# A change to a kernel

A Trainium2 kernel in raw Bass. Each change is traced through the code before it is run; then its result is given, and at the end why.

## The inputs

From the reference program:

~~~python
D_MODEL = 2048
BATCH = 1
SEQ = 256
DEPTH = 1
DEC_BATCH = 8
DEC_SEQ = 8
PAST_LEN = 256
PAGE_SIZE = 128
N_HEADS = 16
HEAD_DIM = D_MODEL // N_HEADS
KV_HEADS = 4
Q_PER_KV = N_HEADS // KV_HEADS
IDX_HEADS = 16
IDX_DIM = 64
TOPK_MAX = 256
Q_BLOCK = 64
N_BUCKETS = 32
MAX_DISTANCE = 128
HG_EXPAND = 128
HG_HEADS = D_MODEL // HG_EXPAND
HG_DK = HG_EXPAND
HG_DV = D_MODEL // HG_HEADS
HG_CHUNK = 32
MEM_LEN = 256
X_HEADS = 4
X_HEAD_DIM = D_MODEL // X_HEADS
D_FF = 11 * D_MODEL // 4
CONV_W = 3
EPS = 1e-6
A_WIDTH = N_HEADS * HEAD_DIM
KV_WIDTH = KV_HEADS * HEAD_DIM
B_WIDTH = HG_HEADS * HG_DV
HG_KWIDTH = HG_HEADS * HG_DK
MERGE_WIDTH = A_WIDTH
MIX_SIZES = (A_WIDTH, KV_WIDTH, KV_WIDTH, IDX_HEADS * IDX_DIM, IDX_HEADS, IDX_DIM,
             HG_KWIDTH, HG_KWIDTH, B_WIDTH, B_WIDTH, MERGE_WIDTH, MERGE_WIDTH)
MIX_WIDTH = sum(MIX_SIZES)
kernel_name = 'hybrid_dsa_hgrn2_memxattn_convffn_step'
~~~

The reference program's inputs, by name, type and shape:

~~~text
x_prompt: float32 [1, 256, 2048]
x_sample: float32 [8, 8, 2048]
mem_prompt: float32 [1, 256, 2048]
cache_k: float32 [1, 20, 128, 4, 128]
cache_v: float32 [1, 20, 128, 4, 128]
cache_idx_k: float32 [1, 20, 128, 64]
cache_mem_k: float32 [1, 8, 256, 4, 512]
cache_mem_v: float32 [1, 8, 256, 4, 512]
state_hgrn: float32 [1, 8, 16, 128, 128]
state_conv: float32 [1, 8, 2, 5632]
page_table: int32 [8, 2]
rel_bias: float32 [32, 16]
hg_lb: float32 [2, 2048]
g_pre_mix: float32 [1, 2048]
w_in: float32 [1, 2048, 16464]
hg_norm: float32 [1, 2048]
w_out: float32 [1, 2048, 2048]
g_post_mix: float32 [1, 2048]
g_pre_x: float32 [1, 2048]
g_mem: float32 [1, 2048]
w_xq: float32 [1, 2048, 2048]
w_xk: float32 [1, 2048, 2048]
w_xv: float32 [1, 2048, 2048]
w_xo: float32 [1, 2048, 2048]
g_post_x: float32 [1, 2048]
g_pre_ffn: float32 [1, 2048]
w_up: float32 [1, 2048, 11264]
conv_w: float32 [1, 3, 5632]
conv_b: float32 [1, 5632]
w_down: float32 [1, 5632, 2048]
g_post_ffn: float32 [1, 2048]
~~~

## The kernel

This version passes the check below. Parts that the changes do not touch are left out, as marked.

~~~python
import math
from contextlib import ExitStack
import numpy as np
# ... lines 4 to 9 stand in the diff
AX = mybir.AxisListType
P = 128
D = 2048
KD = D // P
SEQ = 256
DB, DT = 8, 8
NS = DB * DT
T = SEQ + NS
# ... lines 18 to 27 left out
NB, NHG = 32, 16
XH, XD = 4, 4
FF = 5632
FT = FF // P
LV = 7
# ... lines 33 to 38 stand in the diff
O_HQ, O_HF, O_HI, O_HG, O_GA, O_GB = 4176, 6224, 8272, 10320, 12368, 14416
DIST0 = PAST + DT - 1
# ... lines 41 to 51 left out
CONST = {}
# ... lines 53 to 56 left out
    CONST[_name] = (_at, _cols)
# ... lines 58 to 97 left out
class Steps:
    def __init__(self, eng, sem):
        self.eng, self.sem, self.base, self.n = eng, sem, 0, 0
    def did(self, ins):
        ins.then_inc(self.sem, 1)
        self.n += 1
    def sync(self):
        self.eng.wait_ge(self.sem, self.base + self.n)
    def then(self, ins):
        self.did(ins)
        self.sync()
    def enter(self, it, per):
        self.start, self.per = self.base + self.n, per
        self.base, self.n = self.start + it * per, 0
    def leave(self, count):
        assert self.n == self.per, (self.n, self.per)
        self.base, self.n = self.start + count * self.per, 0
def hybrid_layer(nc, A, O, const_dram):
    ctx = ExitStack()
    with ctx:
# ... lines 118 to 124 stand in the diff
        top = [0]
        def take(*shape):
# ... lines 127 to 138 stand in the diff
        def const(name, rows=P):
            o, n = CONST[name]
            return consts[0:rows, o:o + n]
        ident, ones = const("ident"), const("ones")
        level = const("level").rearrange("p (l t) -> p l t", l=8)
        level_s = const("level_s", NS).rearrange("p (l t) -> p l t", l=4)
        causal = const("causal").rearrange("p (a k) -> p a k", a=2)
        par = take(3, P)
# ... lines 147 to 154 stand in the diff
        var = take(T)
        ntmp = take(T)
        sqbuf = take(2, T)
        BASE = top[0]
# ... lines 159 to 161 left out
        MIX = top[0]
# ... lines 163 to 171 left out
        top[0] = C0
# ... lines 173 to 189 left out
        top[0] = C0
        x_rows = take(3, D)
        TA = top[0]
        top[0] = C0 - 1024 - 4096
        top[0] = C0 + 1024
# ... lines 195 to 207 left out
        top[0] = C0 - 4096
# ... lines 209 to 211 left out
        top[0] = TA
        m_rows = take(2, D)
        junk = hT.rearrange("p a b -> p (a b)")[:, 0:D]
# ... lines 215 to 221 stand in the diff
        hq = take(T)
        vh = take(3, P)
# ... lines 224 to 239 left out
        o_n = take(T)
        o_r = take(T)
# ... lines 242 to 253 stand in the diff
        pxT = take(2, MEM)
        pp = take(2, XH, MEM)
        ppT = take(2, 2 * SEQ)
        smx2 = take(8, 4)
# ... lines 258 to 265 stand in the diff
        cvt = take(2, T)
        zb = take(2, T)
# ... lines 268 to 274 stand in the diff
            x_loaded mem_loaded const_loaded par_loaded pages_loaded wik_loaded ikpage_loaded rel_loaded
            slab_used bank_free act_step dve_step pool_step small_set
# ... lines 277 to 281 left out
            q_staged v_staged bm_ready s_mm s_read s_max s_exp s_prob p_T p_evac pv_mm o_evac
            kv_loaded0 kv_loaded1 kt_T kt_evac b_staged
# ... lines 284 to 290 stand in the diff
            """.split()}
        N = type("Semaphores", (), S)
        slab_ready = [sem(f"slab{j}_ready") for j in range(R)]
# ... lines 294 to 298 left out
        B_HG = 64
        B_OUT = B_HG + 6 * NHG
        B_XQ, B_XO = B_OUT + KD, B_OUT + 2 * KD
# ... lines 302 to 307 stand in the diff
        TOK = [(0, P), (P, P), (SEQ, NS)]
        x_rows_of = [A["x_prompt"][0, 0:P], A["x_prompt"][0, P:SEQ], A["x_sample"].rearrange("b t d -> (b t) d")]
# ... lines 310 to 324 left out
        def two_back(it, per, g):
            return it * per + max(g - 1, 0)
        block = ctx.enter_context(nc.Block())
        @block.sync
        def _(sp):
# ... lines 330 to 332 left out
            def slab(s, j, src):
                sp.wait_ge(N.slab_used, s - (R - 1))
                sp.dma_start(ring[:, j], src).then_inc(slab_ready[j], 16)
# ... lines 336 to 339 left out
            for j in range(R):
                sp.dma_start(ring[:, j], w_in[:, :, O_IQ + j * P:O_IQ + (j + 1) * P]).then_inc(slab_ready[j], 16)
# ... lines 342 to 349 left out
            with sp.Fori(0, NHG // 2) as it:
                for e in range(2):
                    for g, col in enumerate((O_HF, O_HQ, O_HI, O_HG, O_GA, O_GB)):
                        n = 6 * e + g
                        slab(it * 12 + B_HG + n, n % R, w_in[:, :, ds(it * (2 * P) + col + e * P, P)])
                        if g == 4:
                            sp.wait_ge(N.head_done, two_back(it, 2, e))
# ... lines 357 to 359 left out
            sp.wait_ge(N.head_done, NHG)
            sp.wait_ge(N.state_sent, 32 * NHG)
# ... lines 362 to 384 left out
            sp.wait_ge(N.vx_evac, KD + DB)
# ... lines 386 to 392 left out
            with sp.Fori(0, KD) as it:
                for j in range(R):
                    sp.wait_ge(N.slab_used, it * R + B_DOWN + j - (R - 1))
                    sp.dma_start(ring[:, j, 0:DOWN_K], w_down[:, j * DOWN_K:(j + 1) * DOWN_K, ds(it * P, P)])\
                      .then_inc(slab_ready[j], 16)
# ... lines 398 to 407 left out
        def _(pe):
            mm, tr = nc.tensor.matmul, nc.tensor.transpose
            def project(s0, tiles, rhs, n=T):
                with pe.Fori(0, tiles // R) as it:
                    for j in range(R):
                        pe.wait_ge(slab_ready[j], it * 16 + 16 * (s0 // R + 1))
# ... lines 414 to 419 stand in the diff
                pe.wait_ge(N.bank_free, free)
                for m, (t0, rows) in enumerate(tiles):
                    for k in range(KD):
                        last = mm(bank(j % 2)[0:rows, m * P:(m + 1) * P], xx[:, k, t0:t0 + rows], ring[:, j, k, :],
                                  start=k == 0, stop=k == KD - 1)
                last.then_inc(N.slab_used, 1)
# ... lines 426 to 466 left out
            mm(bank(4)[:, 64:64 + NS], const("heads_of", H), iwT[0:H, SEQ:T], start=True, stop=True).then_inc(N.iw_T, 1)
# ... lines 468 to 484 left out
            def sample_scores(b):
                if b >= 2:
                    pe.wait_ge(N.sidx_relu, b - 1)
                mm(bank(6 + b % 2)[:, 0:L_S], iq_s[:, b], ik_all[:, b], start=True, stop=True).then_inc(N.sidx_mm, 1)
# ... lines 489 to 577 left out
            def head(it, e):
# ... lines 579 to 582 left out
                def project_one(g):
                    ready, j, free = tile(g)
                    pe.wait_ge(slab_ready[j], ready)
                    pe.wait_ge(N.bank_free, free)
                    for k in range(KD):
                        last = mm(bank(j % 2)[:, 0:T], ring[:, j, k, :], hT[:, k, :], start=k == 0, stop=k == KD - 1)
                    last.then_inc(N.slab_used, 1)
                project_one(0)
                project_one(1)
                ready, j, free = tile(2)
                project_rows(ready, j, free, hT, TOK)
                project_one(3)
                pe.wait_ge(N.head_done, it * 2 + e)
# ... lines 596 to 612 left out
                mm(bank(4)[:, 0:P], keN[:, 0], vh[:, 0], start=True, stop=True).then_inc(N.s1_mm, 1)
# ... lines 614 to 625 left out
                for b in range(DB):
                    c = slice(SEQ + b * DT, SEQ + (b + 1) * DT)
                    last = mm(o[:, c], s_old[:, e, b], qb[:, c], start=False, stop=b == DB - 1, skip_group_check=True)
# ... lines 629 to 631 left out
                mm(bank(7)[:, 0:T], ones, osq, start=True, stop=True).then_inc(N.ss_mm, 1)
            with pe.Fori(0, NHG // 2) as it:
                head(it, 0)
                head(it, 1)
            def norm_sums(i, pre):
                pe.wait_ge(N.n_sum, i + 1)
                mm(bank(2)[:, 0:T], ones, sqacc, start=True, stop=True).then_inc(N.n_mm, 1)
                if pre:
                    for f in range(KD):
                        pe.wait_ge(N.n_sq, i * KD + f + 1)
# ... lines 642 to 651 stand in the diff
                    last = tr(bank(2 + c % 2)[:, dt * P:(dt + 1) * P],
                              kx[:, e, c % 2, (c // 2) * 512 + dt * P:(c // 2) * 512 + (dt + 1) * P], ident)
# ... lines 654 to 656 left out
            def sample_chunk(it, e, c):
                chunk_evac_wait((it * 2 + e) * 4, c)
                x, mt = c // 2, c % 2
                for dt in range(XD):
                    last = mm(bank(0)[:, ds(it * 64 + mt * 256 + e * 32 + x * 8, 8)], kxT[:, mt, dt],
                              qx[:, 4 * x + dt, ds(it * 16 + SEQ + e * DT, DT)], start=dt == 0, stop=dt == XD - 1)
                if c == 7:
                    last.then_inc(N.kx_used, 1)
            with pe.Fori(0, DB // 2) as it:
# ... lines 666 to 694 left out
            for x in range(XH):
# ... lines 696 to 704 left out
                for dt in range(XD):
                    n = x * XD + dt
                    if n >= 2:
                        pe.wait_ge(N.vx_evac, n - 1)
# ... lines 709 to 718 left out
            with pe.Fori(0, DB // 2) as it:
                for e in range(2):
                    pe.wait_ge(kx_loaded[e], it * 16 + 6 * 16)
                    pe.wait_ge(N.vx_evac, it * 2 + max(e - 1, 0) + 16)
                    for n in range(KD):
                        for mt in range(2):
                            last = mm(bank(2 + e)[:, n * DT:(n + 1) * DT], kx[:, e, mt, n * P:(n + 1) * P],
# ... lines 726 to 740 stand in the diff
                    pe.wait_ge(N.bank_free, it * 2 + B_DOWN + e + FREE - 1)
                    for j in range(R):
                        pe.wait_ge(slab_ready[j], it * 32 + 16 * (B_DOWN // R + e + 1))
                        for k in range(DOWN_K):
                            kk = j * DOWN_K + k
                            last = mm(bank(e)[:, 0:T], ring[:, j, k, :], yT[:, kk, :], start=kk == 0, stop=kk == FT - 1)
                        last.then_inc(N.slab_used, 1)
            norm_sums(2, False)
            for f in range(FT):
# ... lines 750 to 752 left out
                last = tr(bank(4 + g % 2)[0:18, c * P:(c + 1) * P], conv_new[:, f, :], ident)
                if c == 3:
                    last.then_inc(N.cn_T, 1)
            pe.wait_ge(N.n_x, 3 * KD)
# ... lines 757 to 766 left out
        def _(dve):
# ... lines 768 to 776 left out
            V.tensor_scalar(small[:, 8:13], small[:, 0:5], 1.0 / D, EPS, ALU.mult, ALU.add).then_inc(N.var_ready, 1)
# ... lines 778 to 793 left out
            V.tensor_tensor(t2_, l1, t0_, ALU.subtract).then_inc(N.lb_max, 1)
# ... lines 795 to 806 left out
            for f in range(KD - 2):
                dve.wait_ge(N.row_T, 3 * f + 1)
                V.tensor_copy(xT[:, f], bank(f % 2)[:, 0:T]).then_inc(N.x_evac, 1)
            dve.wait_ge(N.idx_zero, 2)
            dve.wait_ge(N.bank_free, 8 + FREE)
# ... lines 812 to 820 left out
            for n in range(16):
# ... lines 822 to 824 left out
                for hp in range(2):
                    dst = score[:, qt, 0:kk] if j == 0 and hp == 0 else score_t[:, (2 * n + hp) % 4, 0:kk]
# ... lines 827 to 836 left out
            def top(w, rounds, rows):
# ... lines 838 to 907 left out
            def head(it, e):
                k1 = it * 2 + e + 1
                s0 = it * 12 + B_HG + 6 * e + FREE
                dve.wait_ge(N.bank_free, s0 + 1)
# ... lines 912 to 914 left out
                V.tensor_scalar(f_e, f_k, pcol[:, 1:2], pcol[:, 0:1], ALU.mult, ALU.add).then_inc(N.f_ready, 1)
# ... lines 916 to 935 left out
                dve.wait_ge(N.bank_free, s0 + 2)
# ... lines 937 to 942 left out
                for b in range(3):
                    rows, nl, w = (P, LV + 1, P) if b < 2 else (NS, LVS + 1, NS)
                    src = (bank(2 + 2 * b, 2) if b < 2 else bank(6)[0:NS, 0:nl * NS]).rearrange("p (l t) -> p l t", l=nl)
# ... lines 946 to 954 left out
                dve.wait_ge(N.state_sent, it * 64 + 32 * e)
# ... lines 956 to 963 left out
                V.tensor_scalar(osq, bank(7)[:, 0:T], 1.0 / P, EPS, ALU.mult, ALU.add).then_inc(N.v_ready, 1)
                dve.wait_ge(N.bank_free, s0 + 6)
                st.did(V.tensor_scalar(gate[:, 0:2], gate[:, 0:2], 1.0, None, ALU.add))
                st.sync()
                st.then(V.scalar_tensor_tensor(gate[:, 1], gate[:, 2], 1.0, gate[:, 1], ALU.add, ALU.mult))
# ... lines 969 to 971 left out
                st.then(refine(o_r, osq, ntmp))
# ... lines 973 to 975 left out
                st.then(V.tensor_tensor(gate[:, 0], gate[:, 0], zq[:, ds(it * 2 + e, 1)].rearrange("p o t -> p (o t)"), ALU.mult))
                V.tensor_tensor(uT[:, ds(it * 2 + e, 1)].rearrange("p o t -> p (o t)"), gate[:, 0], o_n, ALU.add)\
                    .then_inc(N.head_done, 1)
            with dve.Fori(0, NHG // 2) as it:
                st.enter(it, 2 * HEAD_STEPS)
                head(it, 0)
# ... lines 982 to 987 stand in the diff
                    st.enter(it, 4)
                    for e in range(2):
                        y = hT[:, ds(it * 2 + e, 1)].rearrange("p o t -> p (o t)")
                        dve.wait_ge(N.bank_free, it * 2 + free0 + e + 1)
                        st.then(V.tensor_tensor(ntmp, y, y, ALU.mult))
                        st.then(V.tensor_tensor(sqacc, sqacc, ntmp, ALU.add))
                st.leave(KD // 2)
                V.memset(rstd[:, 0:1], 0.0).then_inc(N.n_sum, 1)
            def post_norm(i, nv, g_post, g_pre, mmv):
                dve.wait_ge(N.n_mm, mmv)
                V.tensor_scalar(var, bank(2)[:, 0:T], 1.0 / D, EPS, ALU.mult, ALU.add).then_inc(N.n_var, 1)
                dve.wait_ge(N.n_seed, nv)
                dve.wait_ge(N.n_var, nv)
                st.then(refine(rstd, var, ntmp))
                for f in range(KD):
                    V.scalar_tensor_tensor(hT[:, f], hT[:, f], g_post[:, f:f + 1], rstd, ALU.mult, ALU.mult)\
                        .then_inc(N.n_t, 1)
                if g_pre is None:
                    return
                dve.wait_ge(N.n_mm, mmv + KD)
                V.tensor_scalar(var, bank(3)[:, 0:T], 1.0 / D, EPS, ALU.mult, ALU.add).then_inc(N.n_var, 1)
                dve.wait_ge(N.n_seed, nv + 1)
# ... lines 1010 to 1027 stand in the diff
            evac_even(None, 0, 64)
            dve.wait_ge(N.kx_used, 9)
            for qt in range(2):
# ... lines 1031 to 1040 left out
                V.tensor_tensor(pp[:, qt], pp[:, qt], smx2[:, qt, :].rearrange("p (x o) -> p x o", o=1)
                                .broadcast_to([P, XH, MEM]), ALU.mult).then_inc(N.px_prob, 1)
            dve.wait_ge(N.sx_exp, 2)
# ... lines 1044 to 1050 stand in the diff
            V.tensor_copy(conv_old.rearrange("p f c -> p (f c)")[:, 512:FT * 16], bank(5)[:, 0:FT * 16 - 512])\
# ... lines 1052 to 1081 stand in the diff
                m, g = i // 4, i % 4
                rows = TOK[m][1]
# ... lines 1084 to 1086 left out
        def _(act):
# ... lines 1088 to 1090 left out
            def met():
                act.wait_ge(N.const_loaded, 16)
            for g, r0, src in parameter_rows(A):
                act.dma_start(par_rows[r0:r0 + src.shape[0], g, :], src).then_inc(N.par_loaded, 16)
# ... lines 1095 to 1109 left out
            for f in range(KD):
                if f >= KD - 2:
                    act.wait_ge(N.row_T, 3 * f + 1)
                    F(xT[:, f], bank(f % 2)[:, 0:T], ACT.Copy).then_inc(N.bank_free, 1)
                act.wait_ge(N.row_T, 3 * f + 2)
                F(hT[:, f], bank(2 + f % 2)[:, 0:T], ACT.Copy, scale=G_PRE_MIX[:, f:f + 1]).then_inc(N.h_evac, 1)
                act.wait_ge(N.row_T, 3 * f + 3)
                F(mT[:, f], bank(4 + f % 2)[:, 0:MEM], ACT.Copy, scale=G_MEM[:, f:f + 1]).then_inc(N.m_evac, 1)
            def evacuate(s0, tiles, dst, n=T):
                with act.Fori(0, tiles // 2) as it:
                    for e in range(2):
                        act.wait_ge(N.slab_used, it * 2 + s0 + e + 1)
                        met()
                        F(dst[:, ds(it * 2 + e, 1), 0:n].rearrange("p o t -> p (o t)"), bank(e)[:, 0:n], ACT.Copy)\
                            .then_inc(N.bank_free, 1)
# ... lines 1125 to 1133 left out
            for j in range(R):
                act.wait_ge(N.slab_used, B_V + j + 1)
                F(vN[:, 0:2, j * P:(j + 1) * P], bank(j % 2)[:, 0:2 * P].rearrange("p (m c) -> p m c", m=2), ACT.Copy)
                F(vN[0:NS, 2, j * P:(j + 1) * P], bank(j % 2)[0:NS, 2 * P:3 * P], ACT.Copy).then_inc(N.bank_free, 1)
# ... lines 1138 to 1155 left out
            for which, dst in ((0, new_mk), (1, new_mv)):
                with act.Fori(0, 4) as it:
                    act.wait_ge(N.memo_sent, it * 16 + 64 * which)
                    for j in range(R):
                        act.wait_ge(N.slab_used, it * R + B_MEM + 16 * which + j + 1)
                        F(mem_out[:, :, j * P:(j + 1) * P], bank(j % 2)[:, 0:2 * P].rearrange("p (m c) -> p m c", m=2), ACT.Copy)\
                            .then_inc(N.bank_free, 1)
# ... lines 1163 to 1179 left out
            with act.Fori(0, KVH) as it:
                act.wait_ge(N.s_mm, it * QPK)
                met()
                F(qs, zq[:, ds(it * QPK, QPK), 0:SEQ], ACT.Copy).then_inc(N.q_staged, 1)
# ... lines 1184 to 1188 left out
            with act.Fori(0, DB // 2) as it:
                for e in range(2):
# ... lines 1191 to 1195 left out
                    F(rep_b[0:NS, e], const("spread", NS)[:, ds(it * 256 + e * P, P)], ACT.Copy).then_inc(N.b_staged, 1)
# ... lines 1197 to 1209 left out
            def head(it, e):
                k1 = it * 2 + e + 1
                s0 = it * 12 + B_HG + 6 * e
                def b(g):
                    return bank((6 * e + g) % 2)
                act.wait_ge(N.slab_used, s0 + 1)
                F(f_e, b(0)[:, 0:T], ACT.Exp, scale=-1.0).then_inc(N.bank_free, 1)
                act.wait_ge(N.f_ready, k1)
                F(eb, f_e, ACT.Ln).then_inc(N.logf_ready, 1)
                act.wait_ge(N.slab_used, s0 + 2)
                F(hq, b(1)[:, 0:T], ACT.Copy).then_inc(N.bank_free, 1)
# ... lines 1221 to 1225 left out
                act.wait_ge(N.slab_used, s0 + 3)
                st.did(F(vh[:, 0:2], b(2)[:, 0:2 * P].rearrange("p (m c) -> p m c", m=2), ACT.Copy))
                F(vh[0:NS, 2], b(2)[0:NS, 2 * P:3 * P], ACT.Copy).then_inc(N.bank_free, 1)
                act.wait_ge(N.slab_used, s0 + 4)
                act.wait_ge(N.head_done, it * 2 + e)
                st.did(F(hgr, b(3)[:, 0:T], ACT.Copy))
                F(gate[:, 2], b(3)[:, 0:T], ACT.Exp, scale=-1.0).then_inc(N.bank_free, 1)
# ... lines 1233 to 1235 left out
                act.wait_ge(N.slab_used, s0 + 5)
                F(gate[:, 0], b(4)[:, 0:T], ACT.Exp, scale=-1.0).then_inc(N.bank_free, 1)
# ... lines 1238 to 1241 left out
                act.wait_ge(N.slab_used, s0 + 6)
                F(gate[:, 1], b(5)[:, 0:T], ACT.Exp, scale=-1.0).then_inc(N.bank_free, 1)
# ... lines 1244 to 1246 left out
            with act.Fori(0, NHG // 2) as it:
                st.enter(it, 2 * 7)
                head(it, 0)
                head(it, 1)
            st.leave(NHG // 2)
            def seed(nv):
# ... lines 1253 to 1258 stand in the diff
                    for f in range(KD):
                        act.wait_ge(N.n_x, i * KD + f + 1)
                        if f >= 2:
# ... lines 1262 to 1272 stand in the diff
                    act.wait_ge(N.kx_T, cc + 1)
                    F(kxT[:, 1].rearrange("p a b -> p (a b)"), bank(3), ACT.Copy).then_inc(N.kx_eact, 1)
            with act.Fori(0, DB // 2) as it:
# ... lines 1276 to 1289 left out
            for x in range(XH):
                act.wait_ge(N.px_T, x + 1)
                F(ppT[:, x % 2], bank(2 + x % 2), ACT.Copy).then_inc(N.px_evac, 1)
                for dt in range(XD):
                    n = x * XD + dt
                    act.wait_ge(N.vx_mm, n + 1)
                    F(qx[:, n, 0:SEQ], bank(4 + n % 2)[:, 0:SEQ], ACT.Copy).then_inc(N.vx_evac, 1)
            act.wait_ge(N.sx_pT, 1)
            F(pxT.rearrange("p a b -> p (a b)"), bank(6), ACT.Copy).then_inc(N.sx_pevac, 1)
            with act.Fori(0, DB // 2) as it:
                for e in range(2):
                    act.wait_ge(N.vx_mm, it * 2 + e + KD + 1)
# ... lines 1302 to 1322 stand in the diff
                    met()
                    F(hT[:, ds(it * 2 + e, 1)].rearrange("p o t -> p (o t)"), bank(e)[:, 0:T], ACT.Copy)\
                        .then_inc(N.bank_free, 1)
            norm(2, 5, 0, False)
            for g in range(FT // 4):
# ... lines 1328 to 1335 left out
        def _(pool):
            G = nc.gpsimd
# ... lines 1338 to 1344 left out
            G.memset(ikz, 0.0).then_inc(N.idx_zero, 1)
            G.memset(iq_s, 0.0).then_inc(N.idx_zero, 1)
# ... lines 1347 to 1351 left out
            pool.wait_ge(N.bank_free, B_QQ + FREE)
            for dst, src in ((new_k, key_out[:, 0:2]), (new_ks, key_out[0:NS, 2]), (new_v, vN[:, 0:2]),
                             (new_vs, vN[0:NS, 2]), (new_ik, ik_out[:, 0:2]), (new_iks, ik_out[0:NS, 2])):
                pool.dma_start(dst, src).then_inc(N.out_sent, 16)
# ... lines 1356 to 1371 left out
            def page_loads(pool_it, e, first):
                for pg in range(NPG):
                    at = pool_it * 4 + (2 * e + pg) if not first else 2 * e + pg
                    src = pages[0:1, ds(at, 1)] if not first else pages[0:1, at:at + 1]
# ... lines 1376 to 1382 left out
            with pool.Fori(0, KVH) as it:
                for g in range(QPK):
                    pool.wait_ge(N.s_read, two_back(it, QPK, g))
                    hrow = toep[:, ds(it * QPK + g, 1), :].rearrange("p o k -> p (o k)")
                    G.tensor_tensor(bm[:, g % 2, 0:P], hrow[:, P:SEQ], sel_p[:, 0, 0:P], ALU.add).then_inc(N.bm_ready, 1)
                    G.tensor_tensor(bm[:, g % 2, P:384], hrow, sel_p[:, 1, :], ALU.add).then_inc(N.bm_ready, 1)
# ... lines 1389 to 1392 left out
            with pool.Fori(0, NHG // 2) as it:
                for e in range(2):
                    k1 = it * 2 + e + 1
                    pool.wait_ge(N.head_done, it * 2 + e)
                    pool.wait_ge(N.o_evac, H + DB)
                    G.tensor_copy(pcol, head_par[:, ds(it * 2 + e, 1), :].rearrange("p o c -> p (o c)"))\
                        .then_inc(N.pcol_ready, 1)
                    pool.wait_ge(N.bank_free, it * 12 + B_HG + 6 * e + 3 + FREE)
                    G.tensor_tensor(v_m[0:NS], vh[0:NS, 2].rearrange("p (o v) -> p o v", o=1).broadcast_to([NS, DB, P]),
                                    const("seq_of", NS).rearrange("p (b o) -> p b o", o=1).broadcast_to([NS, DB, P]),
                                    ALU.mult).then_inc(N.vm_ready, 1)
                    pool.wait_ge(N.st_ready, k1)
# ... lines 1405 to 1416 stand in the diff
                    f = ds(it * 2 + e, 1)
                    pool.wait_ge(N.y_done, two_back(it, 2, e))
                    G.tensor_copy(pcf[:, e], conv_par[:, f, :].rearrange("p o c -> p (o c)")).then_inc(N.ctx_ready, 1)
                    G.tensor_copy(a_ext[:, e, SEQ + 2:].rearrange("p (b t) -> p b t", t=DT + 2)[:, :, 0:2],
                                  conv_old[:, f, :].rearrange("p o (b t) -> p (o b) t", t=2)).then_inc(N.ctx_ready, 1)
            add_residual(2)
            pool.wait_ge(N.out_sent, 96)
            pool.wait_ge(N.state_sent, 32 * NHG)
            pool.wait_ge(N.memo_sent, 128)
OUT_SHAPES = {
    "y_prompt": (1, SEQ, D), "y_sample": (DB, DT, D),
# ... lines 1428 to 1430 left out
    "new_hgrn_prompt": (1, 1, NHG, P, P), "new_hgrn_sample": (1, DB, NHG, P, P),
# ... lines 1432 to 1446 left out
~~~

## The check

Each version is built for the chip and then run in the instruction-level simulator with its race detector on. The run must end, and the outputs must be finite and agree with the reference within bounds. A version can fail by a data race, a semaphore race, a deadlock, NaN or inf, wrong values, a read of memory that it has not written, or a refusal by the build. The simulator fills memory that was never written with NaN and refuses most reads of bytes that still belong to an earlier tile. The race detector takes semaphore waits and drains, with what follows from them, as order. Queue order serves between TensorE's matmuls and transposes, except in the row-tile case below; on another engine it does not order a compute instruction's write after an earlier compute instruction's read, whatever the distance. It also counts as data races, when nothing orders them, two engines on one PSUM bank and 32-partition quadrant, reads included; two matmuls from different row tiles of one tiling mode into one bank and quadrant; and two Pool instructions in which different Q7 cores both read or both write the same 16 partitions, the cores being counted from each operand's start partition. A wait on an engine's compute instruction covers its earlier compute instructions. Most reads of SBUF or PSUM bytes last written under another tensor's name are refused, padding included.

## Change 1, to the kernel above

~~~diff
--- before.py
+++ after.py
@@ -4,6 +4,7 @@
 import concourse.bass as bass
 from concourse import mybir
 FP32 = mybir.dt.float32
+FP32R = mybir.dt.float32r
 I32 = mybir.dt.int32
 ALU = mybir.AluOpType
 ACT = mybir.ActivationFunctionType
@@ -33,6 +34,7 @@
 LVS = 3
 R = 4
 DOWN_K = FT // R
+ARENA = 53184 - R * KD * P - KD * T
 EPS = 1e-6
 NEG = -1e30
 O_Q, O_K, O_V, O_IQ, O_IW, O_IK = 0, 2048, 2560, 3072, 4096, 4112
@@ -118,7 +120,12 @@
         def sem(name):
             return ctx.enter_context(nc.semaphore(name))
         ds = bass.ds
-        arena = ctx.enter_context(nc.sbuf_tensor("arena", [P, 53120], FP32))
+        ring_at = -(-nc.sbuf_base // 64) * 64
+        ring = ctx.enter_context(nc.sbuf_tensor("ring", [P, R, KD, P], FP32))[:]
+        h_at = ring_at + 4 * R * KD * P
+        hT = ctx.enter_context(nc.sbuf_tensor("h", [P, KD, T], FP32))[:]
+        arena_at = h_at + 4 * KD * T
+        arena = ctx.enter_context(nc.sbuf_tensor("arena", [P, ARENA], FP32))
         pages = ctx.enter_context(nc.sbuf_tensor("pages", [1, DB * NPG], I32))
         psum = ctx.enter_context(nc.psum_tensor("psum", [P, 8 * 512], FP32))
         bias_dram = nc.dram_tensor("bias_by_distance", (H, P, NDIST), FP32, kind="Internal").ap()
@@ -127,12 +134,23 @@
             n = int(np.prod(shape))
             a = arena[:, top[0]:top[0] + n]
             top[0] += n
-            assert top[0] <= 53120, (top[0])
+            assert top[0] <= ARENA
             if len(shape) == 2:
                 a = a.rearrange("p (a b) -> p a b", a=shape[0])
             elif len(shape) == 3:
                 a = a.rearrange("p (a b c) -> p a b c", a=shape[0], b=shape[1])
             return a
+        def alias(name, offset, *shape):
+            return nc.alloc_sbuf_tensor_at(name, [P] + list(shape), FP32R, offset=offset)[:]
+        h_lo = alias("h_low", h_at, KD, T)
+        w_lo = alias("w_low", ring_at, R, KD, P)
+        def take_split(name, *shape):
+            low = alias(name, arena_at + 4 * top[0], *shape)
+            return take(*shape), low
+        def take_high(name, *shape):
+            high = alias(name, arena_at + 4 * top[0], *shape)
+            take(*shape)
+            return high
         def bank(i, n=1):
             return psum[:, 512 * i:512 * (i + n)]
         consts = take(NCONST)
@@ -147,8 +165,6 @@
         head_par = take(NHG, 3)
         conv_par = take(FT, 4)
         xT = take(KD, T)
-        hT = take(KD, T)
-        ring = take(R, KD, P)
         small = take(64)
         sqacc = take(T)
         rstd = take(T)
@@ -215,7 +231,7 @@
         diag = take(5, P)
         par_rows = zq.rearrange("p a b -> p (a b)")[:, 0:384].rearrange("p (g c) -> p g c", g=3)
         top[0] = MIX
-        uT = take(KD, T)
+        uT, u_lo = take_split("u_low", KD, T)
         f_e = take(T)
         f_k = take(T)
         f_b = take(T)
@@ -242,12 +258,14 @@
         pcol = take(3)
         TF = top[0]
         top[0] = BASE
-        qx = take(KD, T)
-        uX = MIX
+        qx, q_lo = take_split("q_low", KD, T)
         top[0] = MIX + KD * T
         kx = take(2, 2, D)
+        x_hi = take_high("x_high", KD, T)
+        w_hi = take_high("w_high", 2, KD, P)
+        SPLIT_AT = top[0] - KD * T - 2 * KD * P
+        top[0] = CONST["level"][0]
         kxT = take(2, XD, P)
-        TOPX = top[0]
         top[0] = MIX
         sxT = take(2, 4 * MEM // 4)
         px = take(2, MEM)
@@ -258,8 +276,12 @@
         assert top[0] <= MIX + KD * T
         top[0] = BASE
         yT = take(FT, T)
+        top[0] = BASE + 3 * D
         conv_rows = take(FF)
+        assert top[0] <= BASE + FT * T
+        top[0] = CONST["level"][0]
         conv_old = take(FT, 16)
+        top[0] = BASE + FT * T
         conv_new = take(FT, 18)
         a_ext = take(2, SEQ + 2 + DB * (DT + 2))
         cv = take(2, T)
@@ -268,7 +290,7 @@
         gl = take(2, T)
         pcf = take(2, 4)
         x_out = conv_rows
-        TJ = top[0]
+        assert top[0] <= SPLIT_AT
         top[0] = BASE
         y_rows = take(3, D)
         S = {n: sem(n) for n in """
@@ -284,7 +306,7 @@
             f_ready logf_ready d_ready e_ready qk_ready a_mm aT_ready ke_T keN_ready s1_mm s1_ready st_mm
             vm_ready o_mm osq_ready ss_mm v_ready r_seed st_ready state_sent head_done pcol_ready
             sold_loaded0 sold_loaded1
-            n_sum n_mm n_var n_seed n_t n_x n_sq n_done
+            n_sum n_mm n_var n_seed n_t n_x n_sq n_h slab_hi slab_lo in_hi in_lo
             kx_loaded0 kx_loaded1 kx_T kx_edve kx_eact kx_used sx_evac sx_T sx_max sx_exp sx_prob sx_pT sx_pevac
             px_max px_exp px_prob px_T px_evac vx_mm vx_evac
             conv_loaded conv_T conv_evac ctx_ready c_ready g_ready y_done cn_T cn_evac xo_T xo_edve xo_eact final_sent
@@ -302,6 +324,10 @@
         B_UP = B_XO + KD
         B_DOWN = B_UP + 2 * FT
         B_END = B_DOWN + R * KD
+        SPLIT_OUT = 4
+        SPLIT_XQ = SPLIT_OUT + KD
+        SPLIT_XO = SPLIT_XQ + 4
+        SPLIT_UP = SPLIT_XO + KD
         FREE = 2
         ATT_S = float(P) ** -0.5
         X_S = float(512) ** -0.5
@@ -414,6 +440,18 @@
                         pe.wait_ge(N.bank_free, it * R + s0 + j + FREE - 1)
                         for k in range(KD):
                             last = mm(bank(j % 2)[:, 0:n], ring[:, j, k, :], rhs[:, k, :], start=k == 0, stop=k == KD - 1)
+                        last.then_inc(N.slab_used, 1)
+            def project_split(s0, tiles, lo, split):
+                pe.wait_ge(N.in_lo, split)
+                with pe.Fori(0, tiles // R) as it:
+                    for j in range(R):
+                        pe.wait_ge(N.slab_lo, it * R + s0 - B_OUT + j + 1)
+                        pe.wait_ge(N.bank_free, it * R + s0 + j + FREE - 1)
+                        for k in range(KD):
+                            wh = w_hi[:, j % 2, k, :]
+                            mm(bank(j % 2)[:, 0:T], wh, x_hi[:, k, :], start=k == 0, stop=False)
+                            mm(bank(j % 2)[:, 0:T], wh, lo[:, k, :], start=False, stop=False)
+                            last = mm(bank(j % 2)[:, 0:T], w_lo[:, j, k, :], x_hi[:, k, :], start=False, stop=k == KD - 1)
                         last.then_inc(N.slab_used, 1)
             def project_rows(s_ready, j, free, xx, tiles):
                 pe.wait_ge(slab_ready[j], s_ready)
@@ -642,10 +680,9 @@
                         last = mm(bank(3)[:, 0:T], ones, sqbuf[:, f % 2], start=f == 0, stop=f == KD - 1)
                         last.then_inc(N.n_mm, 1)
             pe.wait_ge(N.head_done, NHG)
-            project(B_OUT, 16, uT)
+            project_split(B_OUT, 16, u_lo, SPLIT_OUT)
             norm_sums(0, True)
-            pe.wait_ge(N.n_done, 2)
-            project(B_XQ, 16, hT)
+            project_split(B_XQ, 16, h_lo, SPLIT_XQ)
             pe.wait_ge(N.bank_free, B_XQ + KD + FREE)
             def chunk_T(c, e):
                 for dt in range(XD):
@@ -726,15 +763,14 @@
                                       pxT[:, mt, ds(it * 64 + e * 32 + (n // 4) * 8, DT)], start=mt == 0, stop=mt == 1)
                     last.then_inc(N.vx_mm, 1)
             pe.wait_ge(N.vx_evac, 16 + DB)
-            project(B_XO, 16, qx)
+            project_split(B_XO, 16, q_lo, SPLIT_XO)
             norm_sums(1, True)
             pe.wait_ge(N.conv_loaded, 16)
             for f in range(FT):
                 last = tr(bank(4 + f // 32)[:, (f % 32) * 16:(f % 32) * 16 + 16], conv_rows[0:16, f * P:(f + 1) * P],
                           ident[0:16, 0:16])
             last.then_inc(N.conv_T, 1)
-            pe.wait_ge(N.n_done, 4)
-            project(B_UP, 2 * FT, hT)
+            project_split(B_UP, 2 * FT, h_lo, SPLIT_UP)
             pe.wait_ge(N.y_done, FT)
             with pe.Fori(0, KD // 2) as it:
                 for e in range(2):
@@ -982,6 +1018,25 @@
                 head(it, 1)
             st.leave(NHG // 2)
             dve.wait_ge(N.head_done, NHG)
+            def slab_low(n, j):
+                dve.wait_ge(N.slab_hi, n - B_OUT + 1)
+                V.tensor_tensor(w_lo[:, j], ring[:, j], w_hi[:, j % 2].bitcast(FP32), ALU.subtract).then_inc(N.slab_lo, 1)
+            def squares_split(s0):
+                st.then(V.memset(sqacc, 0.0))
+                def four(it, last):
+                    for j in range(R):
+                        if j < R - 1 or not last:
+                            slab_low(it * R + s0 + j + 1, (j + 1) % R)
+                        y = hT[:, ds(it * R + j, 1)].rearrange("p o t -> p (o t)")
+                        dve.wait_ge(N.bank_free, it * R + s0 + FREE + j + 1)
+                        st.then(V.tensor_tensor(ntmp, y, y, ALU.mult))
+                        st.then(V.tensor_tensor(sqacc, sqacc, ntmp, ALU.add))
+                with dve.Fori(0, KD // R - 1) as it:
+                    st.enter(it, 2 * R)
+                    four(it, False)
+                st.leave(KD // R - 1)
+                four(KD // R - 1, True)
+                V.memset(rstd[:, 0:1], 0.0).then_inc(N.n_sum, 1)
             def squares(i, free0):
                 st.then(V.memset(sqacc, 0.0))
                 with dve.Fori(0, KD // 2) as it:
@@ -1010,18 +1065,22 @@
                 dve.wait_ge(N.n_var, nv + 1)
                 st.then(refine(rstd, var, ntmp))
                 for f in range(KD):
-                    last = V.scalar_tensor_tensor(hT[:, f], xT[:, f], g_pre[:, f:f + 1], rstd, ALU.mult, ALU.mult)
-                    if f in (KD // 2 - 1, KD - 1):
-                        last.then_inc(N.n_done, 1)
-                dve.wait_ge(N.n_done, 2 * (i + 1))
-            squares(0, B_OUT + FREE)
+                    V.scalar_tensor_tensor(hT[:, f], xT[:, f], g_pre[:, f:f + 1], rstd, ALU.mult, ALU.mult).then_inc(N.n_h, 1)
+                dve.wait_ge(N.n_h, KD * (i + 1))
+            slab_low(B_OUT, 0)
+            squares_split(B_OUT)
+            slab_low(B_XQ, 0)
             post_norm(0, 1, G_POST_MIX, G_PRE_X, 1)
             def evac_even(it, e, n0):
                 for c in range(0, 8, 2):
                     cc = n0 + c if it is None else it * 16 + 8 * e + c
                     dve.wait_ge(N.kx_T, cc + 1)
                     V.tensor_copy(kxT[:, 0].rearrange("p a b -> p (a b)"), bank(2)).then_inc(N.kx_edve, 1)
-            dve.wait_ge(N.state_sent, 32 * NHG)
+            for j in range(1, R):
+                slab_low(B_XQ + j, j)
+            with dve.Fori(1, KD // R) as it:
+                for j in range(R):
+                    slab_low(it * R + B_XQ + j, j)
             with dve.Fori(0, DB // 2) as it:
                 evac_even(it, 0, 0)
                 evac_even(it, 1, 0)
@@ -1044,7 +1103,10 @@
             st.then(V.reciprocal(smx2[:, 6, 0:2], smx2[:, 7, 0:2]))
             for rt in range(2):
                 V.tensor_scalar(px[:, rt], px[:, rt], smx2[:, 6, rt:rt + 1], None, ALU.mult).then_inc(N.sx_prob, 1)
-            squares(1, B_XO + FREE)
+            slab_low(B_XO, 0)
+            squares_split(B_XO)
+            for j in range(2):
+                slab_low(B_UP + j, j)
             post_norm(1, 3, G_POST_X, G_PRE_FFN, 1 + KD + 1)
             dve.wait_ge(N.conv_T, 1)
             st.did(V.tensor_copy(conv_old.rearrange("p f c -> p (f c)")[:, 0:512], bank(4)))
@@ -1052,30 +1114,38 @@
                 .then_inc(N.conv_evac, 1)
             st.did(V.memset(a_ext[:, :, 0:2], 0.0))
             st.sync()
-            with dve.Fori(0, FT // 2) as it:
+            def conv_gate(it, e, more):
+                f1 = it * 2 + e + 1
+                if more:
+                    slab_low(it * R + B_UP + 2 * e + 2, (2 * e + 2) % R)
+                dve.wait_ge(N.ctx_ready, it * 4 + 2 * e + 2)
+                dve.wait_ge(N.bank_free, it * 4 + B_UP + 2 * e + 1 + FREE)
+                ap = a_ext[:, e, 0:SEQ + 2]
+                asm = a_ext[:, e, SEQ + 2:].rearrange("p (b t) -> p b t", t=DT + 2)
+                cp = cv[:, e, 0:SEQ]
+                cs = cv[:, e, SEQ:T].rearrange("p (b t) -> p b t", t=DT)
+                st.did(V.tensor_scalar(cp, ap[:, 0:SEQ], pcf[:, e, 0:1], pcf[:, e, 3:4], ALU.mult, ALU.add))
+                st.then(V.tensor_scalar(cs, asm[:, :, 0:DT], pcf[:, e, 0:1], pcf[:, e, 3:4], ALU.mult, ALU.add))
+                st.did(V.scalar_tensor_tensor(cp, ap[:, 1:SEQ + 1], pcf[:, e, 1:2], cp, ALU.mult, ALU.add))
+                st.then(V.scalar_tensor_tensor(cs, asm[:, :, 1:DT + 1], pcf[:, e, 1:2], cs, ALU.mult, ALU.add))
+                st.did(V.scalar_tensor_tensor(cp, ap[:, 2:SEQ + 2], pcf[:, e, 2:3], cp, ALU.mult, ALU.add))
+                V.scalar_tensor_tensor(cs, asm[:, :, 2:DT + 2], pcf[:, e, 2:3], cs, ALU.mult, ALU.add)\
+                    .then_inc(N.c_ready, 1)
+                if more:
+                    slab_low(it * R + B_UP + 2 * e + 3, (2 * e + 3) % R)
+                tail = conv_new[:, ds(it * 2 + e, 1), :].rearrange("p o c -> p (o c)")
+                st.did(V.tensor_copy(tail[:, 0:2], ap[:, SEQ:SEQ + 2]))
+                st.did(V.tensor_copy(tail[:, 2:18].rearrange("p (b t) -> p b t", t=2), asm[:, :, DT:DT + 2]))
+                dve.wait_ge(N.g_ready, f1)
+                V.tensor_tensor(yT[:, ds(it * 2 + e, 1)].rearrange("p o t -> p (o t)"), gl[:, e], zb[:, e], ALU.mult)\
+                    .then_inc(N.y_done, 1)
+            with dve.Fori(0, FT // 2 - 1) as it:
                 st.enter(it, 2 * 7)
-                for e in range(2):
-                    f1 = it * 2 + e + 1
-                    dve.wait_ge(N.ctx_ready, it * 4 + 2 * e + 2)
-                    dve.wait_ge(N.bank_free, it * 4 + B_UP + 2 * e + 1 + FREE)
-                    ap = a_ext[:, e, 0:SEQ + 2]
-                    asm = a_ext[:, e, SEQ + 2:].rearrange("p (b t) -> p b t", t=DT + 2)
-                    cp = cv[:, e, 0:SEQ]
-                    cs = cv[:, e, SEQ:T].rearrange("p (b t) -> p b t", t=DT)
-                    st.did(V.tensor_scalar(cp, ap[:, 0:SEQ], pcf[:, e, 0:1], pcf[:, e, 3:4], ALU.mult, ALU.add))
-                    st.then(V.tensor_scalar(cs, asm[:, :, 0:DT], pcf[:, e, 0:1], pcf[:, e, 3:4], ALU.mult, ALU.add))
-                    st.did(V.scalar_tensor_tensor(cp, ap[:, 1:SEQ + 1], pcf[:, e, 1:2], cp, ALU.mult, ALU.add))
-                    st.then(V.scalar_tensor_tensor(cs, asm[:, :, 1:DT + 1], pcf[:, e, 1:2], cs, ALU.mult, ALU.add))
-                    st.did(V.scalar_tensor_tensor(cp, ap[:, 2:SEQ + 2], pcf[:, e, 2:3], cp, ALU.mult, ALU.add))
-                    V.scalar_tensor_tensor(cs, asm[:, :, 2:DT + 2], pcf[:, e, 2:3], cs, ALU.mult, ALU.add)\
-                        .then_inc(N.c_ready, 1)
-                    tail = conv_new[:, ds(it * 2 + e, 1), :].rearrange("p o c -> p (o c)")
-                    st.did(V.tensor_copy(tail[:, 0:2], ap[:, SEQ:SEQ + 2]))
-                    st.did(V.tensor_copy(tail[:, 2:18].rearrange("p (b t) -> p b t", t=2), asm[:, :, DT:DT + 2]))
-                    dve.wait_ge(N.g_ready, f1)
-                    V.tensor_tensor(yT[:, ds(it * 2 + e, 1)].rearrange("p o t -> p (o t)"), gl[:, e], zb[:, e], ALU.mult)\
-                        .then_inc(N.y_done, 1)
-            st.leave(FT // 2)
+                conv_gate(it, 0, True)
+                conv_gate(it, 1, True)
+            st.leave(FT // 2 - 1)
+            conv_gate(FT // 2 - 1, 0, True)
+            conv_gate(FT // 2 - 1, 1, False)
             squares(2, B_DOWN + FREE)
             post_norm(2, 5, G_POST_FFN, None, 2 * (1 + KD) + 1)
             for i in range(0, 12, 2):
@@ -1253,6 +1323,29 @@
                 act.wait_ge(N.n_var, nv)
                 st.then(F(rstd, var, ACT.Ln))
                 F(rstd, rstd, ACT.Exp, scale=-0.5).then_inc(N.n_seed, 1)
+            def slab_high(j, ready, free=None):
+                act.wait_ge(slab_ready[j], ready)
+                if free is not None:
+                    act.wait_ge(N.slab_used, free)
+                F(w_hi[:, j % 2], ring[:, j], ACT.Copy).then_inc(N.slab_hi, 1)
+            def first_high(n):
+                slab_high(0, 16 * (n // R + 1), n - 1)
+            def evacuate_split(s0, dst):
+                def four(it, last):
+                    for j in range(R):
+                        if j < R - 1 or not last:
+                            n = s0 + j + 1
+                            slab_high(n % R, it * 16 + 16 * (n // R + 1), it * R + n - 1)
+                        act.wait_ge(N.slab_used, it * R + s0 + j + 1)
+                        met()
+                        F(dst[:, ds(it * R + j, 1), 0:T].rearrange("p o t -> p (o t)"), bank(j % 2)[:, 0:T], ACT.Copy)\
+                            .then_inc(N.bank_free, 1)
+                with act.Fori(0, KD // R - 1) as it:
+                    four(it, False)
+                four(KD // R - 1, True)
+            def input_high(src):
+                for q in range(4):
+                    F(x_hi[:, 4 * q:4 * q + 4], src[:, 4 * q:4 * q + 4], ACT.Copy).then_inc(N.in_hi, 1)
             def norm(i, nv, mmv, pre):
                 seed(nv)
                 if pre:
@@ -1262,11 +1355,18 @@
                             act.wait_ge(N.n_mm, mmv + f - 1)
                         F(sqbuf[:, f % 2], xT[:, f], ACT.Square).then_inc(N.n_sq, 1)
                     seed(nv + 1)
-            evacuate(B_OUT, 16, hT)
+                    for f in range(KD):
+                        act.wait_ge(N.n_h, i * KD + f + 1)
+                        F(x_hi[:, f], hT[:, f], ACT.Copy).then_inc(N.in_hi, 1)
+            act.wait_ge(N.head_done, NHG)
+            act.wait_ge(N.state_sent, 32 * NHG)
+            first_high(B_OUT)
+            input_high(uT)
+            evacuate_split(B_OUT, hT)
+            first_high(B_XQ)
             act.wait_ge(N.n_sum, 1)
             norm(0, 1, 1, True)
-            act.wait_ge(N.state_sent, 32 * NHG)
-            evacuate(B_XQ, 16, qx)
+            evacuate_split(B_XQ, qx)
             def evac_odd(it, e, n0):
                 for c in range(1, 8, 2):
                     cc = n0 + c if it is None else it * 16 + 8 * e + c
@@ -1302,21 +1402,36 @@
                     met()
                     F(qx[:, :, ds(it * 16 + SEQ + e * DT, DT)], bank(2 + e)[:, 0:P].rearrange("p (n t) -> p n t", t=DT),
                       ACT.Copy).then_inc(N.vx_evac, 1)
-            evacuate(B_XO, 16, hT)
+            first_high(B_XO)
+            act.wait_ge(N.vx_evac, KD + DB)
+            input_high(qx)
+            evacuate_split(B_XO, hT)
+            first_high(B_UP)
+            slab_high(1, 16 * (B_UP // R + 1), B_UP)
             norm(1, 3, 1 + KD + 1, True)
-            with act.Fori(0, FT // 2) as it:
-                for e in range(2):
-                    s0 = it * 4 + B_UP + 2 * e
-                    act.wait_ge(N.slab_used, s0 + 1)
-                    act.wait_ge(N.y_done, two_back(it, 2, e))
-                    F(a_ext[:, e, 2:SEQ + 2], bank(0)[:, 0:SEQ], ACT.Copy)
-                    F(a_ext[:, e, SEQ + 2:].rearrange("p (b t) -> p b t", t=DT + 2)[:, :, 2:DT + 2],
-                      bank(0)[:, SEQ:T].rearrange("p (b t) -> p b t", t=DT), ACT.Copy).then_inc(N.bank_free, 1)
-                    act.wait_ge(N.slab_used, s0 + 2)
-                    F(zb[:, e], bank(1)[:, 0:T], ACT.Copy).then_inc(N.bank_free, 1)
-                    act.wait_ge(N.c_ready, it * 2 + e + 1)
-                    act.wait_ge(N.bank_free, s0 + 2 + FREE)
-                    F(gl[:, e], cv[:, e], ACT.Gelu_apprx_tanh).then_inc(N.g_ready, 1)
+            def conv_input(it, e, more):
+                s0 = it * 4 + B_UP + 2 * e
+                act.wait_ge(N.slab_used, s0 + 1)
+                act.wait_ge(N.y_done, two_back(it, 2, e))
+                F(a_ext[:, e, 2:SEQ + 2], bank(0)[:, 0:SEQ], ACT.Copy)
+                F(a_ext[:, e, SEQ + 2:].rearrange("p (b t) -> p b t", t=DT + 2)[:, :, 2:DT + 2],
+                  bank(0)[:, SEQ:T].rearrange("p (b t) -> p b t", t=DT), ACT.Copy).then_inc(N.bank_free, 1)
+                j = (2 * e + 2) % R
+                ready = it * 16 + 16 * ((B_UP + 2 * e + 2) // R + 1)
+                if more:
+                    slab_high(j, ready)
+                act.wait_ge(N.slab_used, s0 + 2)
+                F(zb[:, e], bank(1)[:, 0:T], ACT.Copy).then_inc(N.bank_free, 1)
+                if more:
+                    slab_high(j + 1, ready)
+                act.wait_ge(N.c_ready, it * 2 + e + 1)
+                act.wait_ge(N.bank_free, s0 + 2 + FREE)
+                F(gl[:, e], cv[:, e], ACT.Gelu_apprx_tanh).then_inc(N.g_ready, 1)
+            with act.Fori(0, FT // 2 - 1) as it:
+                conv_input(it, 0, True)
+                conv_input(it, 1, True)
+            conv_input(FT // 2 - 1, 0, True)
+            conv_input(FT // 2 - 1, 1, False)
             with act.Fori(0, KD // 2) as it:
                 for e in range(2):
                     act.wait_ge(N.slab_used, it * 8 + B_DOWN + 4 * e + 4)
@@ -1405,12 +1520,22 @@
                     pool.dma_start(hg_out_p[ds(it * 2 + e, 1)].rearrange("o c v -> (o c) v"), s2).then_inc(N.state_sent, 16)
                     pool.dma_start(hg_out_s[ds(it * 2 + e, 1)].rearrange("o c b v -> (o c) b v"), s_new)\
                         .then_inc(N.state_sent, 16)
+            def input_low(src, lo, n0, parts):
+                w = KD // parts
+                for q in range(parts):
+                    c = slice(q * w, (q + 1) * w)
+                    pool.wait_ge(N.in_hi, n0 + q + 1)
+                    G.tensor_tensor(lo[:, c], src[:, c], x_hi[:, c].bitcast(FP32), ALU.subtract).then_inc(N.in_lo, 1)
             def add_residual(i):
                 for f in range(KD):
                     pool.wait_ge(N.n_t, i * KD + f + 1)
                     G.tensor_tensor(xT[:, f], xT[:, f], hT[:, f], ALU.add).then_inc(N.n_x, 1)
+            input_low(uT, u_lo, 0, 4)
             add_residual(0)
+            input_low(hT, h_lo, SPLIT_OUT, KD)
+            input_low(qx, q_lo, SPLIT_XQ, 4)
             add_residual(1)
+            input_low(hT, h_lo, SPLIT_XO, KD)
             pool.wait_ge(N.conv_evac, 1)
             with pool.Fori(0, FT // 2) as it:
                 for e in range(2):
~~~

### Trace

1. Hunks in order.
- `FP32R` is added; `ARENA = 53184 - 8192 - 5120 = 39872` words.
- `ring` and `hT` become tensors of their own; `h_at` and `arena_at` are computed by hand.
- `alias` places FP32R tensors over existing bytes: `h_low` on `h`, `w_low` on `ring`, `u_low`, `q_low`, `x_high` and `w_high` on `arena`.
- `kxT` and `conv_old` move to `CONST["level"][0]`; `conv_rows` moves to `BASE + 3*D`, inside `yT`.
- Semaphores: `n_done` goes; `n_h`, `slab_hi`, `slab_lo`, `in_hi`, `in_lo` come. `SPLIT_OUT, XQ, XO, UP` = 4, 20, 24, 40.
- PE: `project_split` replaces four `project` calls, banks 0 and 1, three matmuls per k.
- DVE: `slab_low`, `squares_split`, `conv_gate`; its `state_sent` wait goes.
- ACT: `slab_high`, `evacuate_split`, `input_high`, `conv_input`, copies into `x_hi`.
- Pool: `input_low`.

2. SBUF total, which is near the limit. New: ring 32768 + h 20480 + arena 159488 = 212736 bytes, plus `pages` 64 (if NPG is 2) = 212800. The Trainium skill, SBUF — State Buffer, gives about 208 KiB usable, 212992 bytes. Very little remains for alignment of `ring_at`. The arena shrinks by 13248 words while 13312 words leave it, so the old layouts fit. The new asserts (`top[0] <= ARENA`, `<= SPLIT_AT`) depend on NCONST and MIX, which are left out.

3. Operands. Matmuls pair FP32R with FP32R: `wh` [128,128], `x_hi[:, k, :]` [128,320], output 320 columns in one bank, `start` only on the first matmul of k = 0. ACT, DVE and Pool write FP32R outputs. The Trainium skill does not say whether each engine may write that type. All operands start at partition 0, are 4 bytes wide, and no Pool operand lies in PSUM.

4. Constants: B_OUT = 64 + 96 = 160, B_XQ = 176, B_XO = 192, B_UP = 208, B_DOWN = 296. `in_hi`: `input_high(uT)` gives 1..4, norm 0 gives 5..20, `input_high(qx)` 21..24, norm 1 25..40. Pool waits `n0 + q + 1`: 1..4, 5..20, 21..24, 25..40. PE waits `in_lo` 4, 20, 24, 40. The counts agree.

5. Slab chain for slab n. ACT waits `slab_ready[j]` at 16*(n//4+1): 656 for n = 160; in `four`, j = 3, it = 0 gives n = 164, ring 0, 672. `w_hi[:, n%2]` was last read by PE for slab n-2; `slab_used >= n-1` covers it (160 for n = 161). DVE waits `slab_hi >= n-160+1`, PE waits `slab_lo` at the same number: 1 for slab 160, 136 for slab 295. SP refills slot j only after `slab_used >= s-3`, which follows DVE's write through `slab_lo`. Last trips: ACT `conv_input(21,0,True)` handles slabs 294 and 295 with ready 336 + 848 = 1184 = 16*74; DVE `conv_gate(21,0,True)` uses 84+208+2 = 294 and 295. The totals are 136 on each side.

6. Deadlock? ACT `first_high(176)` waits `slab_used >= 175`, met after slab 174; DVE `slab_low(176,0)` follows `squares_split`, which raises `n_sum`. DVE `slab_low(177..191)` needs ACT's `evacuate_split(B_XQ)`, which interleaves highs one slab ahead of evacuation. `first_high(192)` precedes `vx_evac >= 24`, a count ACT raises itself. In the conv loop DVE waits slab 210 high, which ACT issues after `slab_used >= 209` and `y_done >= 0`; `c_ready` precedes `slab_low(211)`. No cycle forms. Steps per trip remain 7 per `conv_gate`, matching `2 * 7`.

7. Names: who last wrote the bytes of each read?
- `w_lo`: DVE reads `ring[:, j]` (DMA wrote it as "ring") and writes "w_low"; PE reads only `w_lo`; the next DMA rewrites as "ring". Down slabs write `ring[:, j, 0:DOWN_K]` and read only k < 11. Consistent.
- `u_lo`: ACT and Pool read `uT` under "arena", then Pool writes "u_low". `sxT`, `px`, `pp` later reuse MIX; their first writes are in lines that are left out.
- `h_lo`: after Pool writes "h_low" over all of `hT`, `evacuate_split(B_XO, hT)` rewrites every f under "h" before `squares_split` reads it. The down evacuation does the same before `squares(2)`.
- `q_lo`: written after `qx` is complete. `yT`, `conv_rows`, `y_rows` at BASE are written anew under "arena".
- `x_hi`, `w_hi`: read by bitcast under their own names, after ACT writes. The FFN buffers stay below `SPLIT_AT`.
The scheme holds only if `ring_at`, `h_at` and `arena_at` equal the allocator's addresses; sizes 32768 and 20480 are multiples of 64, and the allocator is not printed.

8. Races on the in-place lows. Pool's write to `h_lo[:, f]` follows `in_hi`, which follows ACT's read of `hT[:, f]` and `n_h`. Pool's own `add_residual` read of `hT` is ordered through `n_x`, `n_sq`, `n_mm`, then DVE's write and `n_h`. ACT rewriting `x_hi` in norm 0: PE's reads end at slab 175, and ACT waited `slab_used >= 176`; Pool's reads precede `in_lo`, which PE waited on. `input_high(qx)` follows `slab_used >= 192`. Evacuating B_XO into `hT` follows slab 192, after all XQ reads of `h_lo`. `x_hi` overlays the head buffers; `head_done >= 16` and `state_sent >= 512` precede the first ACT write.

9. DVE on `w_hi`: ACT's rewrite for n+2 waits PE slab n, which waited `slab_lo` for n, so DVE's read is finished. In `conv_input`, `slab_high(j, ready)` has no `free`, yet `slab_used >= s0+1` and `>= s0+2` precede the two calls, covering slabs s0 and s0+1.

10. Removed waits. `n_done` is replaced by `in_lo`, which follows `n_h`. DVE's `state_sent` wait guarded `kxT`; `kxT` now lies on `level`, and DVE reaches it after `slab_hi`, which ACT raises after its `state_sent` wait. `level` is read in the head loop, done by `head_done`. `kxT` takes 1024 words from `level`'s start; `level` is 8 × t columns, 1024 if t = 128, which `w = P` suggests. `conv_old` takes 704 words there, written after `conv_T`, when PE has left `kxT`.

11. `conv_rows` inside `yT`: its load follows `sp.wait_ge(N.vx_evac, KD + DB)` in lines that are left out. `qx` spans BASE..BASE+5120, and `conv_rows` starts at BASE+6144, clear of it. Whether BASE+6144..11776 meets `pp`, `ppT` or `kx` depends on MIX; their readers finish before `vx_evac` 24. `yT` writes follow `conv_T`. `x_out = conv_rows` now clears `y_rows` (6144 words) exactly; its writes over `yT` come in lines that are left out.

12. Values. hi·hi + hi·lo + lo·hi drops only lo·lo. With hi rounded, the omitted term is second order. So the error stays small.

13. Weighing. No printed line gives a certain fault: counts, names and orders close. Open risks are a build refusal (FP32R outputs, the small SBUF margin, arena asserts) and an address mismatch that would turn alias reads into foreign-name reads. The riskiest new access is Pool's in-place write of `h_lo` over `hT`, closed by `pool.wait_ge(N.in_hi, n0 + q + 1)` and `pe.wait_ge(N.in_lo, split)`. The version is expected to pass.

Verdict before the run: it passes the check (chance of passing: 62 in 100).

### Result

The version passed the check.

## Why change 1 passed

A near version read memory that it had not written, or went out of bounds:

~~~text
RuntimeError: Attempt to read data for sbuf tensor w_whole_51 (id: 10) accessed memory that's potentially conflicting with
  - arena (line 123, 
~~~

From that version to this one (the hunks that bear on the fault; 7 others are left out):

~~~diff
--- before.py
+++ after.py
@@ -120,6 +121,10 @@
             return ctx.enter_context(nc.semaphore(name))
         ds = bass.ds
-        arena_at = -(-nc.sbuf_base // 64) * 64
-        arena = ctx.enter_context(nc.sbuf_tensor("arena", [P, 53184], FP32))
+        ring_at = -(-nc.sbuf_base // 64) * 64
+        ring = ctx.enter_context(nc.sbuf_tensor("ring", [P, R, KD, P], FP32))[:]
+        h_at = ring_at + 4 * R * KD * P
+        hT = ctx.enter_context(nc.sbuf_tensor("h", [P, KD, T], FP32))[:]
+        arena_at = h_at + 4 * KD * T
+        arena = ctx.enter_context(nc.sbuf_tensor("arena", [P, ARENA], FP32))
         pages = ctx.enter_context(nc.sbuf_tensor("pages", [1, DB * NPG], I32))
         psum = ctx.enter_context(nc.psum_tensor("psum", [P, 8 * 512], FP32))
@@ -136,11 +141,13 @@
                 a = a.rearrange("p (a b c) -> p a b c", a=shape[0], b=shape[1])
             return a
-        def at_top(name, dtype, *shape):
-            return nc.alloc_sbuf_tensor_at(name, [P] + list(shape), dtype, offset=arena_at + 4 * top[0])[:]
+        def alias(name, offset, *shape):
+            return nc.alloc_sbuf_tensor_at(name, [P] + list(shape), FP32R, offset=offset)[:]
+        h_lo = alias("h_low", h_at, KD, T)
+        w_lo = alias("w_low", ring_at, R, KD, P)
         def take_split(name, *shape):
-            whole, low = at_top(name + "_whole", FP32, *shape), at_top(name + "_low", FP32R, *shape)
-            return take(*shape), whole, low
+            low = alias(name, arena_at + 4 * top[0], *shape)
+            return take(*shape), low
         def take_high(name, *shape):
-            high = at_top(name, FP32R, *shape)
+            high = alias(name, arena_at + 4 * top[0], *shape)
             take(*shape)
             return high
@@ -159,6 +166,4 @@
         conv_par = take(FT, 4)
         xT = take(KD, T)
-        hT, h_whole, h_lo = take_split("h", KD, T)
-        ring, w_whole, w_lo = take_split("w", R, KD, P)
         small = take(64)
         sqacc = take(T)
@@ -1016,5 +1021,5 @@
             def slab_low(n, j):
                 dve.wait_ge(N.slab_hi, n - B_OUT + 1)
-                V.tensor_tensor(w_lo[:, j], w_whole[:, j], w_hi[:, j % 2].bitcast(FP32), ALU.subtract).then_inc(N.slab_lo, 1)
+                V.tensor_tensor(w_lo[:, j], ring[:, j], w_hi[:, j % 2].bitcast(FP32), ALU.subtract).then_inc(N.slab_lo, 1)
             def squares_split(s0):
                 st.then(V.memset(sqacc, 0.0))
@@ -1323,5 +1328,5 @@
                 if free is not None:
                     act.wait_ge(N.slab_used, free)
-                F(w_hi[:, j % 2], w_whole[:, j], ACT.Copy).then_inc(N.slab_hi, 1)
+                F(w_hi[:, j % 2], ring[:, j], ACT.Copy).then_inc(N.slab_hi, 1)
             def first_high(n):
                 slab_high(0, 16 * (n // R + 1), n - 1)
~~~

The rule comes from the check and the message, not from a skill page: most reads of bytes last written under another tensor's name are refused.

The weight ring is the most exposed place. SP fills a slot with `sp.dma_start(ring[:, j], src)`. ACT reads it under that same name in `F(w_hi[:, j % 2], ring[:, j], ACT.Copy)`, after `act.wait_ge(slab_ready[j], ready)`. DVE reads `ring[:, j]` once more and writes the slot as `w_lo[:, j]`. PE reads `w_lo` only after `pe.wait_ge(N.slab_lo, ...)`, and the refill waits on `slab_used`. Each read uses the name of the last writer.

In the near version `ring` was a slice of `arena`, from `take_split("w", R, KD, P)`, so the DMA wrote under `arena`. ACT and DVE read `w_whole[:, j]`, a second tensor on those bytes that no printed line writes. The message names `w_whole_51` against `arena`. It does not name the instruction; the reader is likely ACT's copy in `first_high(B_OUT)`, since DVE waits for `slab_hi`. The printed hunks change no wait, and the message reports a conflict of names, so the fault was the name, not the order.

Reading `ring[:, j]` removes it. Whether `ring` also had to leave `arena` is not run. How the chip rounds FP32R writes is not run either.

The trace in hindsight. Step 7 decided it, by matching reads of `ring` and the aliases to their last writer's name.

The pass settles the doubts of steps 2, 3 and 7: the space fits, the asserts hold, the build accepts FP32R outputs on ACT, DVE and Pool, and no alias read is refused. Step 12's small error holds in the simulator; the chip is not run.

Steps resting on left-out lines or a guess include step 2 (NPG as 2), step 7 (the allocator, the reuse of MIX), step 8 (`x_hi` overlaying head buffers), step 10 (the size of `level`, what `state_sent` guarded) and step 11 (the load of `conv_rows`, the writes of `x_out`).

To carry over. When a change lays a second tensor over existing SBUF bytes with `alloc_sbuf_tensor_at`, check for each read that the last write of those bytes used the same tensor name. Most reads of an alias that is never written, as `w_whole` was in the printed lines, are refused by the check even when the waits are right.
